# A change to a kernel

A Trainium2 kernel in raw Bass. Each change is traced through the code before it is run; then its result is given, and at the end why.

## The inputs

From the reference program:

~~~python
D_MODEL = 1024
BATCH = 1
SEQ = 256
DEPTH = 2
N_META = 16
N_MIXERS = 2
RMS_EPS = 1e-6
MLA_HEADS = 8
QK_NOPE = 128
QK_ROPE = 64
V_HEAD = 128
Q_LORA = 384
KV_LORA = 256
MLA_WIDTH = MLA_HEADS * V_HEAD
ROPE_BASE = 10000.0
Q_BLOCK = 128
MASK_VALUE = -1e30
LRU_WIDTH = 1024
LRU_BLOCKS = 4
LRU_BLOCK = LRU_WIDTH // LRU_BLOCKS
CONV_WIDTH = 4
LRU_C = 8.0
MEM_LEN = 256
HEAD_DIM = 64
SELF_WIDTH = 3 * D_MODEL // 4
N_MOBA_HEADS = SELF_WIDTH // HEAD_DIM
N_DIFF_HEADS = SELF_WIDTH // (2 * HEAD_DIM)
N_MEM_HEADS = 4
MEM_WIDTH = N_MEM_HEADS * HEAD_DIM
A_IN = 3 * SELF_WIDTH + MEM_WIDTH
B_IN = SELF_WIDTH + MEM_WIDTH
D_FF = 4 * D_MODEL
MOBA_BLOCK = 256
MOBA_TOPK = 3
MOBA_Q_CHUNK = 32
ROPE_THETA = 10000.0
EPS = 1e-6
NEG = -1e30
N_A_LAYERS = DEPTH // 2
N_B_LAYERS = DEPTH - N_A_LAYERS
_drawn_inputs = setup_inputs
def setup_inputs(seed=0):
    out = dict(first_inputs(seed))
    for name, value in second_inputs(seed + 1).items():
        if name != "x":
            out[name + "_2"] = value
    return out
def setup_inputs(seed=0):
    import zlib
    import numpy as np
    out = dict(_drawn_inputs(seed))
    spreads = {}
    factors = {'a_norm_g': 8.0,
     'a_q_norm_g': 8.0,
     'a_kv_norm_g': 8.0,
     'b_norm_g': 8.0,
     'b_b_rg': 8.0,
     'b_b_ig': 8.0,
     'final_norm_g': 4.003,
     'a_norm_attn_2': 2.676,
     'a_subln_2': 3.959,
     'a_mem_norm_2': 8.0,
     'a_norm_mlp_2': 3.228,
     'kv_norm_2': 8.0,
     'b_norm_attn_2': 8.0,
     'b_mem_norm_2': 8.0,
     'b_norm_mlp_2': 11.733,
     'final_norm_2': 8.831}
    for name, (base, spread) in spreads.items():
        noise = np.random.default_rng([zlib.crc32(name.encode()), seed]).standard_normal(out[name].shape)
        drawn = base * np.exp(spread * noise) if base else spread * noise
        out[name] = __import__('jax').numpy.asarray(drawn.astype(out[name].dtype))
    for name, factor in factors.items():
        out[name] = (out[name] * factor).astype(out[name].dtype)
    return out
~~~

## The kernel

This version passes the check below. Parts that the changes do not touch are left out, as marked.

~~~python
from collections import deque
from contextlib import ExitStack
import numpy as np
import concourse.bass as bass
from concourse import mybir
F32 = mybir.dt.float32
F32R = mybir.dt.float32r
ACT = mybir.ActivationFunctionType
ALU = mybir.AluOpType
AX_X = mybir.AxisListType.X
P = 128
D = 1024
DT = D // P
SEQ = 256
META = 16
T1 = META + SEQ
EPS = 1e-6
NEG = -1e30
CHUNK = 2048
PAD = 3
HEADS, NOPE, ROPE, Q_LORA, KV_LORA = 8, 128, 64, 384, 256
DIFF_HEADS, MOBA_HEADS, MEM_HEADS, DH = 6, 12, 4, 64
# ... lines 23 to 37 left out
def chunk_order():
    order = [("a_in", 0, i) for i in range(5)]
    order += [("a_uq", 0, 0), ("a_uq", 0, 2), ("a_ukv", 0, 0), ("a_ukv", 0, 1)]
    order += [("a_in", 0, 5), ("a_in", 0, 6), ("a_uq", 0, 1)]
    order += [("a_out", 0, i) for i in range(4)]
    order += [("b_in", 0, i) for i in range(4)] + [("b_gates", 0, i) for i in range(2)]
    order += [("b_in", 0, i) for i in range(4, 8)] + [("mem", 1, i) for i in range(2)]
    order += [("b_out", 0, i) for i in range(4)]
    order += [("mem", 0, i) for i in range(2)]
    for layer in range(2):
        order += [("in2", layer, i) for i in (9, 0, 3, 6, 1, 4, 7, 2, 5, 8)]
        order += [("out2", layer, i) for i in range(4)]
        for kind, quarter in UP_DOWN:
            order += [(kind, layer, 4 * quarter + i) for i in range(4)]
    return order
# ... lines 53 to 57 left out
VEC_AT, _n = {}, 0
for _name, _k in VECTORS:
    VEC_AT[_name] = _n
    _n += _k
# ... lines 62 to 98 stand in the diff
    def take(self):
        return self.free.popleft()
    def give(self, buffer, tokens):
        self.free.append((buffer, tokens))
def program(nc, stream, xT, memT, vecs, consts, out):
    ctx = ExitStack()
    with ctx:
        def sb(name, shape, dt=F32):
# ... lines 107 to 114 stand in the diff
        w_lo = [sb(f"weights_lo{i}", [P, HALF], F32R) for i in range(N_SPLIT)]
        operands = Buffers([(sb(f"operand_hi{i}", [P, DT, T1], F32R), sb(f"operand_lo{i}", [P, DT, T1], F32R))
                            for i in range(N_OPERAND)])
        temps = Buffers([sb(f"temp{i}", [P, 656]) for i in range(N_TEMP)])
# ... lines 119 to 129 left out
        ident = const[:, C_IDENT:C_IDENT + P]
# ... lines 131 to 134 left out
        def vcol(name, i=0):
            return vec[:, VEC_AT[name] + i:VEC_AT[name] + i + 1]
        def region(start, *shape):
            n = int(np.prod(shape))
            assert start + n <= ARENA
            ap = arena[:, start:start + n]
            if len(shape) == 2:
# ... lines 142 to 176 stand in the diff
            n = state["loaded"]
            if n == len(order):
                return
            state["loaded"] += 1
            kt, w = SHAPES[order[n][0]]
            size = kt * w
            pieces = [(0, size, raw_sems[n % N_RAW])]
            if n == 0:
# ... lines 185 to 208 stand in the diff
            n, half = divmod(state["split"], 2)
# ... lines 210 to 219 stand in the diff
                self.n = n = state["used"]
                assert order[n][0] == kind and order[n][1] == layer, (order[n], kind, layer)
                state["used"] += 1
                self.index = order[n][2]
                self.by_inputs, self.kh, self.wh = halves_of(kind, self.index)
                self.begun = -1
            def begin(self, half):
                if half == self.begun:
                    return
                self.begun = half
                while state["split"] < min(2 * self.n + half + N_SPLIT, 2 * len(order)):
                    split_next()
            def part(self, k, c0, c1):
                half, k, c = (k // self.kh, k % self.kh, c0) if self.by_inputs else (c0 // self.wh, k, c0 % self.wh)
                self.begin(half)
                s, a = (2 * self.n + half) % N_SPLIT, k * self.wh + c
                return (w_hi[s][:, a:a + c1 - c0], w_lo[s][:, a:a + c1 - c0], split_tokens[self.n, half, k])
            def done(self, half, token):
                split_free[(2 * self.n + half) % N_SPLIT] = [token]
        waiting_steps = deque()
        def background(stage, rate=1):
            waiting_steps.append((stage, rate))
# ... lines 242 to 251 stand in the diff
        class Operand:
            def __init__(self):
                (self.hi_t, self.lo_t), self.free = operands.take()
                self.ready, self.read = {}, []
                self.base = 0
            def hi(self, k, t0, t1):
                return self.hi_t[:, k, t0:t1]
            def lo(self, k, t0, t1):
                return self.lo_t[:, k, t0:t1]
            def give(self):
                operands.give((self.hi_t, self.lo_t), self.read)
        def split_tile(op, k, src, gain, after, n=1):
            T = src.shape[-1]
            hi, lo = op.hi_t[:, k:k + n, 0:T], op.lo_t[:, k:k + n, 0:T]
            if len(src.shape) == 2:
                hi, lo = op.hi_t[:, k, 0:T], op.lo_t[:, k, 0:T]
            if gain is None:
                t1 = activate(hi, src, ACT.Copy, [after, op.free])
                t2 = tt(lo, src, hi.bitcast(F32), ALU.subtract, [after, op.free, t1])
            else:
                t1 = activate(hi, src, ACT.Copy, [after, op.free], scale=gain)
                t2 = stt(lo, src, gain, hi.bitcast(F32), ALU.mult, ALU.subtract, [after, op.free, t1])
            for i in range(n):
                op.ready[k + i] = [t1, t2]
            return [t1, t2]
        def three(out, w_h, w_l, x_h, x_l, first, last, after, signal, shared=False):
            matmul(out, w_h, x_h, first, False, after, shared=shared)
            matmul(out, w_h, x_l, False, False, shared=shared)
            return matmul(out, w_l, x_h, False, last, signal=signal, shared=shared)
# ... lines 281 to 287 stand in the diff
        def project(kind, layer, op, T, evacuate, t0=0, base=0, hold=False):
            chunk = Chunk(kind, layer)
            kt, w = SHAPES[kind]
            per = 2 if 2 * T <= 512 else 1
            groups = []
            def product(bank, free, m, j, ks):
                for k in ks:
                    w_h, w_l, ready = chunk.part(k, m * P, (m + 1) * P)
                    last = k == kt - 1
                    token = three(bank[:, j * T:(j + 1) * T], w_h, w_l,
                                  op.hi(base + k, t0, t0 + T), op.lo(base + k, t0, t0 + T),
                                  k == 0, last, [ready, free, op.ready[base + k]],
                                  k == ks[-1], shared=chunk.by_inputs)
                return token
            def finished(m0, bank, token):
                view = bank[:, 0:per * T].rearrange("p (n t) -> p n t", n=per)
                held.append((evacuate, chunk.index * (w // P) + m0, view, token, bank))
                if not hold:
                    release()
            if chunk.by_inputs:
                taken = [banks.take() for _ in range(w // P)]
                for half in range(2):
# ... lines 310 to 327 left out
        def project_tokens(kind, layer, op, starts, evacuate, base=0):
            chunk = Chunk(kind, layer)
            kt, w = SHAPES[kind]
            def product(o, t0, c0, c1, ks, free):
                for k in ks:
                    w_h, w_l, ready = chunk.part(k, c0, c1)
# ... lines 334 to 338 left out
            if chunk.by_inputs:
                taken = [banks.take() for _ in starts]
                for half in range(2):
                    for i, (bank, free) in enumerate(taken):
                        token = product(bank[:, 0:w], starts[i], 0, w, range(half * chunk.kh, (half + 1) * chunk.kh),
                                        free)
                        if half:
                            banks.give(bank, evacuate(i, 0, bank[:, 0:w], token))
                        step()
                    chunk.done(half, token)
            else:
                for c0 in range(0, w, chunk.wh):
                    for i, t0 in enumerate(starts):
# ... lines 352 to 355 left out
                    chunk.done(c0 // chunk.wh, token)
            op.read = [token]
        class SquareSum:
            def __init__(self):
                (self.acc, self.free), self.token = temps.take(), None
                self.read = []
            def add(self, src, after):
                n, T = (1, src.shape[-1]) if len(src.shape) == 2 else (src.shape[1], src.shape[2])
                acc = self.acc[:, 0:n * T]
                if n > 1:
                    acc = acc.rearrange("p (n t) -> p n t", n=n)
# ... lines 367 to 373 stand in the diff
                    v = v.rearrange("p (n t) -> p n t", n=n)
# ... lines 375 to 380 stand in the diff
                    self.token = tt(self.acc[:, 0:T], self.acc[:, 0:T], self.acc[:, T:2 * T], ALU.add,
                                    [self.token])
                    self.n = 1
                return self.acc, self.token
            def give(self, read):
                temps.give(self.acc, read)
        def rstd_row(temp, token, n_features, T, row, after):
            bank, free = banks.take()
            t1 = matmul(bank[:, 0:T], ones, temp[:, 0:T], True, True, [token, free], True)
            t2 = ts(row, bank[:, 0:T], 1.0 / n_features, ALU.mult, [t1, after], EPS, ALU.add)
            banks.give(bank, [t2])
            t3 = activate(row, row, ACT.Sqrt, [t2])
            return t1, recip(row, row, [t3])
        def rstd_col(temp, token, n_features, starts, col, after):
            bank, free = banks.take()
            for i, t0 in enumerate(starts):
                t1 = matmul(bank[:, i:i + 1], temp[:, t0:t0 + P], ones[:, 0:1], True, True, [token, free],
                            i == len(starts) - 1)
            t2 = ts(col, bank[:, 0:len(starts)], 1.0 / n_features, ALU.mult, [t1, after], EPS, ALU.add)
            banks.give(bank, [t2])
            t3 = activate(col, col, ACT.Sqrt, [t2])
            return t1, recip(col, col, [t3])
        SWAP = [(r + 16) % 32 for r in range(32)]
        def rope(out, psum, n, T, cos_row, sin_row, token, after):
            a, free_a = temps.take()
            b, free_b = temps.take()
            ap = a[:, 0:n * T].rearrange("p (n t) -> p n t", n=n)
            bp = b[:, 0:n * T].rearrange("p (n t) -> p n t", n=n)
# ... lines 409 to 415 stand in the diff
            temps.give(a, [t5])
            temps.give(b, [t5])
            return [t1], [t5]
        def softmax(prob, psum, scale, mask_ap, token, free, stats, j):
            qn = psum.shape[0]
# ... lines 421 to 428 stand in the diff
            else:
                t1 = reduce(top, psum, ALU.max, [token, free])
                t2 = ts(neg, top, -scale, ALU.mult, [t1])
                t3 = activate(prob, psum, ACT.Exp, [t2, free], scale=scale, bias=neg, accum=total)
                freed = [t1, t3]
            t4 = recip(inv, total, [t3])
            return freed, [t3], [t4], inv
        x_sems = [semaphore(f"x_landed{i}") for i in range(4)]
# ... lines 437 to 444 stand in the diff
            load_next()
        CONST_IN = load(const[:], consts[:, 0:C_LAM], load_sem["constants"])
        lam_in = region(10700, 256)
        LAM_IN = load(lam_in, consts[:, C_LAM:N_CONST], load_sem["lambda"])
        R, RQ, CR, SR, RKV = (rows[:, i, :] for i in range(5))
# ... lines 450 to 455 left out
        for k in range(DT):
            landed = [X_IN[k // 2], VEC_IN]
            split_tile(op, k, x[:, k, :], vcol("a_norm_g", k), landed)
            if k % 2:
                split_first(k // 2)
        for k in range(DT):
            sum_x.add(x[:, k, :], X_IN[k // 2])
        lat_tokens, kr_tokens, gate_tokens = [], [], []
        def statistics_a():
            nonlocal R_READY, ROPE_READY
            temp, t = sum_x.total()
# ... lines 467 to 469 left out
            ROPE_READY = [t1, tt(SR, sin, R, ALU.mult, [R_READY])]
# ... lines 471 to 473 left out
        def evacuate_a_in(m, psum, token):
# ... lines 475 to 481 left out
            if m == 5:
                freed, done = rope(kr, psum, 1, T1, CR, SR, token, ROPE_READY)
# ... lines 484 to 517 left out
        POS_SCALE, NEG_SCALE = L[4], L[5]
# ... lines 519 to 521 left out
        for _ in range(2):
# ... lines 523 to 525 left out
        def statistics_latents():
# ... lines 527 to 535 left out
            ROPE_READY = [t1, tt(SR, sin, RQ, ALU.mult, [RQ_READY, kr_tokens])]
# ... lines 537 to 560 left out
        PROB_AT = [0, META, META + META + P]
# ... lines 562 to 640 left out
        FENCE = everything()
        next_op = Operand()
        sum_x = SquareSum()
        def residual_then_split(T, t0, op, gain, total):
            add = add_to_residual(T, t0)
            def evacuate(m, psum, token):
                freed = add(m, psum, token)
                n = psum.shape[1]
                if gain is not None:
                    for i in range(n):
                        split_tile(op, m + i, x[:, m + i, t0:t0 + T], vcol(gain, m + i), freed)
                total.add(x[:, m:m + n, t0:t0 + T] if n > 1 else x[:, m, t0:t0 + T], freed)
                return freed
            return evacuate
        for _ in range(4):
            project("a_out", 0, y_op, T1, residual_then_split(T1, 0, next_op, "b_norm_g", sum_x))
        y_op.give()
        U = T1 + PAD
        u = region(0, 8, U)
        a_gate = region(0, 8, U)
        uc, rg = region(2200, 8, T1), region(4376, 8, T1)
        ig, silu_b = region(6552, 8, T1), region(8728, 8, SEQ)
        def statistics_b():
            nonlocal R_READY
# ... lines 665 to 671 stand in the diff
            t0 = tt(u[:, m, PAD:U], psum[:, 0, :], R, ALU.mult, [token, R_READY, FENCE])
            c = uc[:, m, :]
            t1 = activate(c, u[:, m, 0:T1], ACT.Identity, [t0, t_pad, FENCE], scale=vcol("b_conv_w", m),
                          bias=vcol("b_conv_b", m))
            for j in range(1, 4):
                t1 = stt(c, u[:, m, j:j + T1], vcol("b_conv_w", 8 * j + m), c, ALU.mult, ALU.add, [t1])
            uc_tokens[m] = t1
            split_tile(uc_op, m, c, None, t1)
            return [t0]
        def evacuate_gate_b(m, psum, token):
            m, n = m - 8, psum.shape[1]
            row = R[:, META:T1].unsqueeze(1).to_broadcast([P, n, SEQ])
            t1 = tt(silu_b[:, m:m + n, :], psum, row, ALU.mult, [token, R_READY, FENCE])
# ... lines 685 to 689 left out
        for _ in range(3):
            project("b_in", 0, next_op, T1, evacuate_u)
        def block_gates(bias, dst, tokens):
            chunk = Chunk("b_gates", 0)
            for m in range(8):
                bank, free = banks.take()
                for k in (2 * (m // 2), 2 * (m // 2) + 1):
                    w_h, w_l, ready = chunk.part(k, P * (m % 2), P * (m % 2) + P)
# ... lines 698 to 708 left out
        def recurrence():
            conv_done = list(uc_tokens.values())
            a_tokens, th_tokens, in_tokens, sqrt_tokens = {}, {}, {}, {}
# ... lines 712 to 714 left out
            for m in range(8):
                th_tokens[m] = activate(th[m], rg[:, m, :], ACT.Tanh, [rg_tokens[m], LRU_READY, in_tokens[m],
                                                                       uc_op.ready[m]],
                                        scale=POS_SCALE[:, m:m + 1])
            yield
            for m in range(8):
                a_tokens[m] = activate(a_gate[:, m, 0:T1], rg[:, m, :], ACT.Exp,
                                       [rg_tokens[m], conv_done, LRU_READY], scale=NEG_SCALE[:, m:m + 1])
                sq_token = activate(rg[:, m, :], a_gate[:, m, 0:T1], ACT.Square, [a_tokens[m], th_tokens[m]])
                th_tokens[m] = stt(th[m], rg[:, m, :], 1.0, th[m], ALU.add, ALU.mult, [sq_token, th_tokens[m]])
                if m == 3:
                    yield
            yield
            for m0 in (0, 4):
                mult = uc[:, m0:m0 + 4, :]
                t = activate(mult, mult, ACT.Sqrt, [th_tokens[m] for m in range(m0, m0 + 4)])
                for m in range(m0, m0 + 4):
                    sqrt_tokens[m] = t
                yield
            while len(gate_tokens) < 8:
                yield
            silu = activate(silu_b, silu_b, ACT.Silu, list(gate_tokens.values()))
            for m in range(8):
# ... lines 738 to 745 stand in the diff
                if m % 2:
                    yield
        MEM_KV = [(region(6656, 2, SEQ), region(7168, 2, SEQ)),
                  (mem_kv[:, 0:512].rearrange("p (n t) -> p n t", n=2),
                   mem_kv[:, 512:1024].rearrange("p (n t) -> p n t", n=2))]
        R_MEM, MEM_COL = RKV[:, 0:SEQ], cols[:, 4:6]
        starts2 = (0, P)
        mem_in = memT.rearrange("(k p) t -> p k t", p=P)
        mem_tokens = {}
        MEM_READY = []
        def split_memory(layer, gain, total):
            op = Operand()
            for i in range(4):
# ... lines 759 to 771 stand in the diff
            MK, MV = MEM_KV[layer]
            def evacuate_mk(m, psum, token):
                row = R_MEM.unsqueeze(1).to_broadcast([P, 2, SEQ])
                mem_tokens["k", layer] = tt(MK, psum, row, ALU.mult, [token, MEM_READY, FENCE])
                return [mem_tokens["k", layer]]
            def evacuate_mv(i, c0, psum, token):
                mem_tokens["v", layer, i] = activate(MV[:, i, :], psum, ACT.Copy, [token, MEM_READY, FENCE],
                                                     scale=cols[:, 4 + i:5 + i])
# ... lines 780 to 784 left out
        def statistics_memory():
            temp, t = sum_mem.total()
            t_pe1, t1 = rstd_row(temp, t, D, SEQ, R_MEM, [FENCE])
            t_pe2, t2 = rstd_col(temp, t, D, starts2, MEM_COL, [FENCE])
            sum_mem.give([t_pe1, t_pe2])
            MEM_READY.extend([t1, t2])
        background(recurrence())
        for _ in range(4):
# ... lines 793 to 798 left out
        FENCE = everything()
        xs = x[:, :, META:T1]
        mem_op = split_memory(0, "a_mem_norm_2", None)
        sum_x = SquareSum()
        for _ in range(4):
# ... lines 804 to 828 left out
        scale = DH ** -0.5
# ... lines 830 to 886 left out
        def head_pairs(n_heads, qt, kt_, v_of, causal, q_after, v_after, y_first):
# ... lines 888 to 901 left out
            for h in range(n_heads + 2):
                if h < n_heads:
                    while causal and ("v", 1, h // 4) not in tokens2:
                        yield
                    prob, free = temps.take()
                    stats, sfree = small.take()
                    done = score_tile(prob, free, stats, sfree, qt[:, h // 2, :], kt_[:, h // 2, :], DH * (h % 2),
                                      TILES if causal else FULL_TILES, causal, q_after(h // 2))
                    normed = normalize(prob, done)
                    small.give(stats, normed)
                    scored.append((h, prob, normed))
                    yield
                if turned:
                    outputs(*turned.popleft())
                if 1 <= h <= n_heads:
                    hh, prob, normed = scored.popleft()
                    turned.append((hh, *transposed(prob, normed, causal)))
                yield
        sums = lru[:, 48:60]
        def differential_attention():
            scored, turned, squared = deque(), deque(), []
            def outputs(h, pt, t_pt):
# ... lines 924 to 926 left out
                matmul(o[:, 0:P], pt[:, 0:P], vv[:, 0, cs], True, True, [ofree, t_pt, v_after])
                matmul(o[:, P:SEQ], pt[:, P:SEQ], vv[:, 0, cs], True, False)
                t3 = matmul(o[:, P:SEQ], pt[:, SEQ:SEQ + P], vv[:, 1, cs], False, True, signal=True)
                temps.give(pt, [t3])
# ... lines 931 to 941 stand in the diff
                        yield
                    parts = []
                    for c in range(2):
                        prob, free = temps.take()
                        stats, sfree = small.take()
                        after = [tokens2["q", h], tokens2["k", h]]
                        parts.append((prob, stats, score_tile(prob, free, stats, sfree, q[:, h, :], kk[:, h, :],
                                                              DH * c, TILES, True, after)))
                        if c == 0:
                            yield
                    (p_0, s_0, d_0), (p_1, s_1, d_1) = parts
                    merged = []
                    for j in range(2):
                        (tp0, ti0, inv0, at, nk), (tp1, ti1, inv1, _, _) = d_0[j], d_1[j]
                        t1 = ts(p_1[:, at:at + nk], p_1[:, at:at + nk], inv1, ALU.mult, [tp1, ti1, SMALL_READY],
                                NEG_LAMBDA, ALU.mult)
                        merged.append(stt(p_0[:, at:at + nk], p_0[:, at:at + nk], inv0, p_1[:, at:at + nk],
                                          ALU.mult, ALU.add, [tp0, ti0, t1]))
                    small.give(s_0, merged)
                    small.give(s_1, merged)
                    temps.give(p_1, merged)
# ... lines 963 to 966 left out
                if 1 <= h <= DIFF_HEADS:
                    hh, prob, merged = scored.popleft()
# ... lines 969 to 971 left out
            t2 = activate(sums, sums, ACT.Sqrt, [t1])
# ... lines 973 to 984 left out
        def mlp(layer, x_op, R_row, statistics, after_sum, total_ready):
            hidden = {}
            down_sums = [banks.take() for _ in range(4)]
            def up(quarter, before=None):
                u_op = hidden[quarter] = Operand()
                def evacuate(m, psum, token):
# ... lines 991 to 995 left out
                    t2 = activate(v, v, ACT.Square, [t1])
# ... lines 997 to 1030 left out
        for layer in range(2):
# ... lines 1032 to 1037 left out
            background(head_pairs(MEM_HEADS, qm, MK, lambda i, h, MV=MV: MV[:, i, h * DH:(h + 1) * DH], False,
                                  lambda p, layer=layer: [tokens2["qm"], mem_tokens["k", layer]],
                                  lambda h, layer=layer: [mem_tokens["v", layer, 0], mem_tokens["v", layer, 1]], 6),
                       rate=2)
            if layer == 1:
                attention = head_pairs(MOBA_HEADS, q, kk, lambda i, h: vv[:, i, h * DH:(h + 1) * DH], True,
                                       lambda p: [tokens2["q", p], tokens2["k", p]],
                                       lambda h: [tokens2["v", 0, h // 4], tokens2["v", 1, h // 4]], 0)
            else:
                attention = differential_attention()
# ... lines 1048 to 1059 left out
            FENCE = everything()
            op = Operand()
            sum_x = SquareSum()
            gain = "a_norm_mlp_2" if layer == 0 else "b_norm_mlp_2"
# ... lines 1064 to 1074 left out
            if layer == 0:
# ... lines 1076 to 1079 left out
                for k in range(DT):
                    split_tile(kv_op, k, xs[:, k, :], vcol("kv_norm_2", k), x_tokens[k])
# ... lines 1082 to 1084 left out
            FENCE = everything()
            tokens2.clear()
        temp, t = sum_x.total()
        t_pe, R_READY = rstd_row(temp, t, D, SEQ, RC, [FENCE])
        for k in range(DT):
            x_tokens[k] = activate(xs[:, k, :], xs[:, k, :], ACT.Copy, [x_tokens[k], FENCE],
                                   scale=vcol("final_norm_2", k))
        out_sem = semaphore("output_written")
        stores = []
        row = RC.unsqueeze(1).to_broadcast([P, 2, SEQ])
        for k in (0, 2, 4):
            stores.append((k, 2, [tt(xs[:, k:k + 2, :], xs[:, k:k + 2, :], row, ALU.mult,
                                     [R_READY, x_tokens[k], x_tokens[k + 1]])]))
            if k == 2:
                for kp in (6, 7):
                    v = xs[:, kp, :]
# ... lines 1101 to 1119 stand in the diff
        @block.vector
        def _(e):
            dve.emit(e)
        @block.tensor
        def _(e):
            pe.emit(e)
        @block.gpsimd
        def _(e):
            pool.emit(e)
def rope_order():
    return [(p % 32) // 16 * 32 + 16 * (p // 32) + p % 16 for p in range(64)]
def rope_columns(first, n_heads, stride):
    return np.concatenate([first + h * stride + np.array(rope_order()) for h in range(n_heads)])
def shape_constants():
    c = np.zeros((P, N_CONST), np.float32)
    c[:, C_IDENT:C_IDENT + P] = np.eye(P, dtype=np.float32)
    c[:, C_ONES:C_ONES + P] = 1.0
    i = np.arange(P)
    c[:, C_MASK + 144:C_MASK + 272] = np.where(i[None, :] <= i[:, None], 0.0, NEG).astype(np.float32)
    inv = (np.float32(10000.0) ** (-np.arange(0, 64, 2, dtype=np.float32) / np.float32(64))).astype(np.float32)
    ang = (np.arange(T1, dtype=np.float32)[:, None] * inv[None, :]).astype(np.float64)
# ... lines 1141 to 1145 left out
def kernel(**inputs):
# ... lines 1147 to 1171 left out
    order = chunk_order()
    stream = np.zeros((len(order), P, CHUNK), np.float32)
# ... lines 1174 to 1183 left out
        for half in range(2):
# ... lines 1185 to 1202 left out
~~~

## The check

Each version is built for the chip and then run in the instruction-level simulator with its race detector on. The run must end, and the outputs must be finite and agree with the reference within bounds. A version can fail by a data race, a semaphore race, a deadlock, NaN or inf, wrong values, a read of memory that it has not written, or a refusal by the build. The simulator fills memory that was never written with NaN and refuses most reads of bytes that still belong to an earlier tile. The race detector takes semaphore waits and drains, with what follows from them, as order. Queue order serves between TensorE's matmuls and transposes, except in the row-tile case below; on another engine it does not order a compute instruction's write after an earlier compute instruction's read, whatever the distance. It also counts as data races, when nothing orders them, two engines on one PSUM bank and 32-partition quadrant, reads included; two matmuls from different row tiles of one tiling mode into one bank and quadrant; and two Pool instructions in which different Q7 cores both read or both write the same 16 partitions, the cores being counted from each operand's start partition. A wait on an engine's compute instruction covers its earlier compute instructions. Most reads of SBUF or PSUM bytes last written under another tensor's name are refused, padding included.

## Change 1, to the kernel above

~~~diff
--- before.py
+++ after.py
@@ -62,37 +62,154 @@
 N_VEC = _n
 C_IDENT, C_ONES, C_MASK, C_COS, C_SIN, C_LAM = 0, 128, 256, 528, 800, 1072
 N_CONST = 1072 + 4 * DH
+class Instruction:
+    def __init__(self, queue, number, issue, after, cost, strand, signal, table, sem, value):
+        self.queue, self.number, self.issue, self.after = queue, number, issue, after
+        self.cost, self.strand, self.signal, self.table = cost, strand, signal, table
+        self.sem, self.value = sem, value
+        self.late = self.end = None
+class Fence:
+    def __init__(self, number):
+        self.number = number
+def flat(tokens):
+    if isinstance(tokens, (Instruction, Fence)):
+        yield tokens
+    elif tokens is not None:
+        for t in tokens:
+            yield from flat(t)
 class Queue:
-    def __init__(self, sem):
-        self.sem, self.count, self.items, self.waited = sem, 0, [], {}
-    def do(self, issue, after=(), signal=True):
-        need = {}
-        for token in flat(after):
-            if token[1] > max(self.waited.get(token[0].name, 0), need.get(token[0].name, (None, 0))[1]):
-                need[token[0].name] = token
-        for name, token in need.items():
-            self.waited[name] = token[1]
-        self.items.append((list(need.values()), issue, signal))
-        if signal:
-            self.count += 1
-        return (self.sem, self.count)
-    def last(self):
-        return [(self.sem, self.count)] if self.count else []
+    def __init__(self, plan, name, sem):
+        self.plan, self.name, self.sem = plan, name, sem
+        self.strand, self.order = "main", []
+        plan.queues.append(self)
+    def do(self, issue, after=(), signal=True, cost=0.1, strand=None, table=None, sem=None, value=None):
+        i = Instruction(self, len(self.plan.all), issue, list(flat(after)), cost, strand or self.strand,
+                        signal, table, sem, value)
+        self.plan.all.append(i)
+        return i
     def emit(self, engine):
-        for waits, issue, signal in self.items:
-            for sem, value in waits:
+        waited = {}
+        for i in self.order:
+            need = {}
+            for sem, value in self.plan.values(i.after):
+                if value > max(waited.get(sem.name, 0), need.get(sem.name, (None, 0))[1]):
+                    need[sem.name] = (sem, value)
+            for name, (sem, value) in need.items():
+                waited[name] = value
                 engine.wait_ge(sem, value)
-            instruction = issue(engine)
-            if signal:
-                instruction.then_inc(self.sem, 1)
-def flat(tokens):
-    if tokens is None:
-        return
-    if isinstance(tokens, tuple) and len(tokens) == 2 and isinstance(tokens[1], int):
-        yield tokens
-        return
-    for t in tokens:
-        yield from flat(t)
+            instruction = i.issue(engine)
+            if i.signal:
+                instruction.then_inc(i.sem, 16 if i.queue.name == "sp" or i.table == "dma" else 1)
+class Plan:
+    LATENCY, TABLE, WINDOW, DMA_START, DMA_TIME = 0.13, 1.3, 60, 1.9, 3.0
+    def __init__(self):
+        self.queues, self.all = [], []
+    def fence(self):
+        return Fence(len(self.all))
+    def values(self, tokens):
+        for t in tokens:
+            if isinstance(t, Instruction):
+                yield t.sem, t.value
+            else:
+                for q in self.queues:
+                    last = max((i.value for i in q.order if i.number < t.number and i.signal and i.sem is q.sem),
+                               default=0)
+                    if last:
+                        yield q.sem, last
+    def latest_starts(self):
+        clock = 0.0
+        for i in self.all:
+            if i.queue.name == "pe":
+                i.late = clock
+                clock += i.cost
+        for i in self.all:
+            if i.late is None:
+                i.late = 1e9
+        for i in reversed(self.all):
+            if i.late > 1e8:
+                i.late = clock
+            for t in i.after:
+                if isinstance(t, Instruction):
+                    t.late = min(t.late, i.late - t.cost - self.LATENCY)
+    def schedule(self):
+        self.latest_starts()
+        waiting = {q: [i for i in self.all if i.queue is q] for q in self.queues}
+        free = {q: 0.0 for q in self.queues}
+        table, dma_free = None, 0.0
+        pe = next(q for q in self.queues if q.name == "pe")
+        strands = {}
+        for i in waiting[pe]:
+            strands.setdefault(i.strand, deque()).append(i)
+        def heads():
+            return [s[0] for s in strands.values() if s]
+        def unit(i):
+            members = []
+            for j in strands[i.strand]:
+                members.append(j)
+                if j.signal:
+                    return members
+        done, lowest, prefix = 0, 0, [0.0]
+        while done < len(self.all):
+            while lowest < len(self.all) and self.all[lowest].end is not None:
+                prefix.append(max(prefix[-1], self.all[lowest].end))
+                lowest += 1
+            def ready(i):
+                at = 0.0
+                for t in i.after:
+                    if isinstance(t, Fence):
+                        if t.number > lowest:
+                            return None
+                        at = max(at, prefix[t.number])
+                    elif t.end is None:
+                        return None
+                    else:
+                        at = max(at, t.end)
+                return at + self.LATENCY
+            best = None
+            for q in self.queues:
+                for n, i in enumerate(heads() if q is pe else waiting[q][:self.WINDOW]):
+                    if q.name in ("sp", "pool") and n:
+                        break
+                    at = ready(i)
+                    if at is None:
+                        continue
+                    start = max(at, free[q])
+                    rank = i.late
+                    if q is pe:
+                        if any(ready(j) is None for j in unit(i)):
+                            continue
+                        rank = {"statistics": 0, "attention": 1}.get(i.strand, 2)
+                    if i.table not in (None, "dma", table):
+                        rank += self.TABLE
+                    key = (start, rank, i.number)
+                    if best is None or key < best[0]:
+                        best = (key, q, n, i, start)
+            _, q, n, i, start = best
+            if q is pe:
+                for j in unit(i):
+                    free[pe] = j.end = max(free[pe], ready(j)) + j.cost
+                    pe.order.append(j)
+                    strands[i.strand].popleft()
+                    done += 1
+                continue
+            waiting[q].pop(n)
+            q.order.append(i)
+            if i.table not in (None, "dma", table):
+                table = i.table
+                start += self.TABLE
+            free[q] = i.end = start + i.cost
+            if q.name == "sp" or i.table == "dma":
+                dma_free = i.end = max(start + self.DMA_START, dma_free) + self.DMA_TIME * i.cost / 0.1
+            done += 1
+        for q in self.queues:
+            count = 0
+            for i in q.order:
+                if i.sem is None:
+                    i.sem = q.sem
+                    count += i.signal
+                    i.value = count
+def columns(ap):
+    return int(np.prod(ap.shape[1:]))
 class Buffers:
     def __init__(self, buffers):
         self.free = deque((b, []) for b in buffers)
@@ -107,8 +224,8 @@
             return ctx.enter_context(nc.sbuf_tensor(name, shape, dt))
         def semaphore(name):
             return ctx.enter_context(nc.semaphore(name))
-        pe, act, dve, pool = (Queue(semaphore(f"{n}_done")) for n in ("pe", "act", "dve", "pool"))
-        sp_items = []
+        plan = Plan()
+        pe, act, dve, pool, sp = (Queue(plan, n, semaphore(f"{n}_done")) for n in ("pe", "act", "dve", "pool", "sp"))
         N_RAW, N_SPLIT, N_OPERAND, N_TEMP = 3, 6, 3, 7
         raw = [sb(f"weights_raw{i}", [P, CHUNK]) for i in range(N_RAW)]
         w_hi = [sb(f"weights_hi{i}", [P, HALF], F32R) for i in range(N_SPLIT)]
@@ -142,35 +259,42 @@
                 ap = ap.rearrange("p (a b) -> p a b", a=shape[0])
             return ap
         def matmul(out, lhsT, rhs, start, stop, after=(), signal=False, shared=False):
+            cost = columns(rhs) * (4.2e-4 if rhs.dtype == F32R else 1.7e-3)
             return pe.do(lambda e: e.matmul(out, lhsT, rhs, start=start, stop=stop, skip_group_check=shared),
-                         after, signal)
+                         after, signal, cost)
         def transpose(out, in_, n, after=(), signal=False):
-            return pe.do(lambda e: e.transpose(out, in_, ident[0:n, 0:n]), after, signal)
+            return pe.do(lambda e: e.transpose(out, in_, ident[0:n, 0:n]), after, signal, 1.7e-3 * n)
+        SETS = {ACT.Exp: "exp", ACT.Silu: "silu", ACT.Sigmoid: "sigmoid", ACT.Tanh: "exp", ACT.Sqrt: "sqrt"}
         def activate(out, in_, func, after, scale=1.0, bias=0.0, accum=None):
+            cost = 0.08 + 8.5e-4 * columns(out) + (0.1 if accum is not None or isinstance(scale, bass.AP) else 0)
             if accum is None:
-                return act.do(lambda e: e.activation(out, in_, func, bias=bias, scale=scale), after)
-            return act.do(lambda e: e.activation(out, in_, func, bias=bias, scale=scale, accum_out=accum), after)
+                return act.do(lambda e: e.activation(out, in_, func, bias=bias, scale=scale), after, cost=cost,
+                              table=SETS.get(func))
+            return act.do(lambda e: e.activation(out, in_, func, bias=bias, scale=scale, accum_out=accum), after,
+                          cost=cost, table=SETS.get(func))
+        def on_dve(out, issue, after, rate=1.0):
+            return dve.do(issue, after, cost=0.07 + 1.05e-3 * rate * columns(out))
         def tt(out, a, b, op, after):
-            return dve.do(lambda e: e.tensor_tensor(out, a, b, op), after)
+            return on_dve(out, lambda e: e.tensor_tensor(out, a, b, op), after)
         def ts(out, a, s1, op0, after, s2=None, op1=None):
             if op1 is None:
-                return dve.do(lambda e: e.tensor_scalar(out, a, s1, None, op0), after)
-            return dve.do(lambda e: e.tensor_scalar(out, a, s1, s2, op0, op1), after)
+                return on_dve(out, lambda e: e.tensor_scalar(out, a, s1, None, op0), after)
+            return on_dve(out, lambda e: e.tensor_scalar(out, a, s1, s2, op0, op1), after)
         def stt(out, a, s, b, op0, op1, after):
-            return dve.do(lambda e: e.scalar_tensor_tensor(out, a, s, b, op0, op1), after)
+            return on_dve(out, lambda e: e.scalar_tensor_tensor(out, a, s, b, op0, op1), after, 1.2)
         def reduce(out, in_, op, after, negate=False):
-            return dve.do(lambda e: e.tensor_reduce(out, in_, AX_X, op, negate=negate), after)
+            return on_dve(in_, lambda e: e.tensor_reduce(out, in_, AX_X, op, negate=negate), after)
         def recip(out, in_, after):
-            return dve.do(lambda e: e.reciprocal(out, in_), after)
+            return on_dve(out, lambda e: e.reciprocal(out, in_), after, 5.5)
         def copy(out, in_, after):
-            return dve.do(lambda e: e.tensor_copy(out, in_), after)
+            return on_dve(out, lambda e: e.tensor_copy(out, in_), after)
         def everything():
-            return pe.last() + act.last() + dve.last() + pool.last()
+            return plan.fence()
         order = chunk_order()
         PIECES = 4
         raw_sems = [semaphore(f"weights_landed{i}") for i in range(N_RAW)]
         piece_sems = [semaphore(f"first_weights_landed{i}") for i in range(PIECES)]
-        split_tokens = {}
+        split_tokens, arrived = {}, {}
         raw_free, split_free = [[] for _ in range(N_RAW)], [[] for _ in range(N_SPLIT)]
         state = {"loaded": 0, "split": 0, "used": 0}
         def load_next():
@@ -185,24 +309,28 @@
                 step = size // PIECES
                 pieces = [(i * step, (i + 1) * step, piece_sems[i]) for i in range(PIECES)]
             for a, b, sem in pieces:
-                sp_items.append((raw_free[n % N_RAW], raw[n % N_RAW][:, a:b], stream[n, :, a:b], sem))
-        def split_columns(n, a, b, landed):
+                r = n % N_RAW
+                dst, src = raw[r][:, a:b], stream[n, :, a:b]
+                value = 16 if n == 0 else 16 * (n // N_RAW + (r != 0))
+                arrived[n, a] = sp.do(lambda e, dst=dst, src=src: e.dma_start(dst, src), raw_free[r],
+                                     cost=0.1 * (b - a) / CHUNK, sem=sem, value=value)
+        def split_columns(n, a, b, in_raw):
             kind, _, index = order[n]
             by_inputs, kh, wh = halves_of(kind, index)
             half, size = a // (kh * wh), kh * wh
             s = (2 * n + half) % N_SPLIT
             src = raw[n % N_RAW][:, a:b]
             hi, lo = w_hi[s][:, a - half * size:b - half * size], w_lo[s][:, a - half * size:b - half * size]
-            t_hi = activate(hi, src, ACT.Copy, [landed, split_free[s]])
-            tokens = [t_hi, tt(lo, src, hi.bitcast(F32), ALU.subtract, [landed, t_hi, split_free[s]])]
+            t_hi = activate(hi, src, ACT.Copy, [in_raw, split_free[s]])
+            tokens = [t_hi, tt(lo, src, hi.bitcast(F32), ALU.subtract, [in_raw, t_hi, split_free[s]])]
             for k in range((a - half * size) // wh, (b - half * size) // wh):
                 split_tokens[n, half, k] = tokens
             return tokens
         def split_first(i):
             size = int(np.prod(SHAPES[order[0][0]])) // PIECES
-            tokens = split_columns(0, i * size, (i + 1) * size, (piece_sems[i], 16))
+            tokens = split_columns(0, i * size, (i + 1) * size, arrived[0, i * size])
+            raw_free[0] = raw_free[0] + tokens
             if i == PIECES - 1:
-                raw_free[0] = tokens
                 state["split"] = 2
                 load_next()
         def split_next():
@@ -210,10 +338,9 @@
             state["split"] += 1
             size = int(np.prod(SHAPES[order[n][0]])) // 2
             r = n % N_RAW
-            landed = (raw_sems[r], 16 * (n // N_RAW + (r != 0)))
-            tokens = split_columns(n, half * size, (half + 1) * size, landed)
+            tokens = split_columns(n, half * size, (half + 1) * size, arrived[n, 0])
+            raw_free[r] = tokens + (raw_free[r] if half else [])
             if half:
-                raw_free[r] = tokens
                 load_next()
         class Chunk:
             def __init__(self, kind, layer):
@@ -242,10 +369,12 @@
         def step():
             if waiting_steps:
                 stage, rate = waiting_steps[0]
+                pe.strand = "attention"
                 for _ in range(rate):
                     if next(stage, "end") == "end":
                         waiting_steps.popleft()
-                        return
+                        break
+                pe.strand = "main"
         def finish_background():
             while waiting_steps:
                 step()
@@ -281,7 +410,9 @@
         held = []
         def release(before=None):
             if before is not None:
+                pe.strand = "statistics"
                 before()
+                pe.strand = "main"
             while held:
                 evacuate, m, view, token, bank = held.pop(0)
                 banks.give(bank, evacuate(m, view, token))
@@ -367,7 +498,7 @@
                 if self.token is None:
                     self.n, self.T = n, T
                     self.token = activate(acc, src, ACT.Square, [after, self.free])
-                    return
+                    return self.token
                 sq, free = temps.take()
                 v = sq[:, 0:n * T]
                 if n > 1:
@@ -375,6 +506,7 @@
                 t1 = activate(v, src, ACT.Square, [after, free])
                 self.token = tt(acc, acc, v, ALU.add, [t1, self.token])
                 temps.give(sq, [self.token])
+                return t1
             def total(self):
                 T = self.T
                 if self.n == 2:
@@ -409,7 +541,7 @@
             cb = cos_row.unsqueeze(1).to_broadcast([P, n, T])
             sb_ = sin_row.unsqueeze(1).to_broadcast([P, n, T])
             t1 = activate(ap, psum, ACT.Copy, [token, free_a])
-            t2 = dve.do(lambda e: e.stream_shuffle(b[:, 0:n * T], a[:, 0:n * T], SWAP), [t1, free_b])
+            t2 = on_dve(b[:, 0:n * T], lambda e: e.stream_shuffle(b[:, 0:n * T], a[:, 0:n * T], SWAP), [t1, free_b])
             t3 = tt(bp, bp, sb_, ALU.mult, [t2, after])
             t4 = tt(ap, ap, cb, ALU.mult, [t2, after])
             t5 = tt(out, ap, bp, ALU.add, [t3, t4, after])
@@ -421,8 +553,8 @@
             top, neg = stats[0:qn, 4 * j:4 * j + 1], stats[0:qn, 4 * j + 1:4 * j + 2]
             total, inv = stats[0:qn, 4 * j + 2:4 * j + 3], stats[0:qn, 4 * j + 3:4 * j + 4]
             if mask_ap is not None:
-                t1 = dve.do(lambda e: e.tensor_tensor_reduce(prob, psum, mask_ap, scale, 3.0 * NEG, ALU.add,
-                                                             ALU.max, top), [token, free])
+                t1 = on_dve(prob, lambda e: e.tensor_tensor_reduce(prob, psum, mask_ap, scale, 3.0 * NEG, ALU.add,
+                                                                   ALU.max, top), [token, free])
                 t2 = ts(neg, top, -1.0, ALU.mult, [t1])
                 t3 = activate(prob, prob, ACT.Exp, [t2], bias=neg, accum=total)
                 freed = [t1]
@@ -437,8 +569,7 @@
         load_sem = {n: semaphore(f"{n}_landed") for n in ("vectors", "constants", "lambda")}
         x_in = xT.rearrange("(k p) t -> p k t", p=P)
         def load(dst, src, sem, after=()):
-            act.do(lambda e: e.dma_start(dst, src).then_inc(sem, 16), after, signal=False)
-            return (sem, 16)
+            return act.do(lambda e: e.dma_start(dst, src), after, cost=0.07, table="dma", sem=sem, value=16)
         VEC_IN = load(vec[:], vecs, load_sem["vectors"])
         X_IN = [load(x[:, 2 * i:2 * i + 2, :], x_in[:, 2 * i:2 * i + 2, :], x_sems[i]) for i in range(4)]
         for _ in range(N_RAW):
@@ -665,7 +796,7 @@
             temp, t = sum_x.total()
             t_pe, R_READY = rstd_row(temp, t, D, T1, R, [FENCE])
             sum_x.give([t_pe])
-        t_pad = dve.do(lambda e: e.memset(u[:, :, 0:PAD], 0.0), [FENCE])
+        t_pad = on_dve(u[:, :, 0:PAD], lambda e: e.memset(u[:, :, 0:PAD], 0.0), [FENCE])
         uc_op = Operand()
         uc_tokens, rg_tokens, ig_tokens, gate_tokens = {}, {}, {}, {}
         def evacuate_u(m, psum, token):
@@ -738,8 +869,8 @@
                 a, inp = a_gate[:, m, 0:T1], ig[:, m, :]
                 t1 = tt(inp[:, 1:T1], inp[:, 1:T1], th[m][:, 1:T1], ALU.mult, [sqrt_tokens[m], in_tokens[m]])
                 h_out = rg[:, m, :]
-                t2 = dve.do(lambda e, h_out=h_out, a=a, inp=inp: e.tensor_tensor_scan(
-                    h_out, a, inp, 0.0, ALU.mult, ALU.add), [t1, th_tokens[m]])
+                t2 = on_dve(h_out, lambda e, h_out=h_out, a=a, inp=inp: e.tensor_tensor_scan(
+                    h_out, a, inp, 0.0, ALU.mult, ALU.add), [t1, th_tokens[m]], 1.2)
                 temp, free = temps.take()
                 t3 = tt(temp[:, 0:SEQ], rg[:, m, META:T1], silu_b[:, m, :], ALU.mult, [t2, free, silu])
                 temps.give(temp, split_tile(y_op, m, temp[:, 0:SEQ], None, t3))
@@ -759,13 +890,13 @@
                 temp, free = temps.take()
                 v = temp[:, 0:2 * SEQ].rearrange("p (n t) -> p n t", n=2)
                 sem = semaphore(f"memory{layer}_landed{i}")
-                sp_items.append((free, v, mem_in[:, 2 * i:2 * i + 2, :], sem))
+                src = mem_in[:, 2 * i:2 * i + 2, :]
+                in_temp = sp.do(lambda e, v=v, src=src: e.dma_start(v, src), free, cost=0.025, sem=sem, value=16)
                 read = []
                 for j in range(2):
-                    read += split_tile(op, 2 * i + j, v[:, j, :], vcol(gain, 2 * i + j), [(sem, 16)])
+                    read += split_tile(op, 2 * i + j, v[:, j, :], vcol(gain, 2 * i + j), in_temp)
                 if total is not None:
-                    total.add(v, (sem, 16))
-                    read.append(act.last())
+                    read.append(total.add(v, in_temp))
                 temps.give(temp, read)
             return op
         def memory_keys_values(layer, op, before=None):
@@ -931,11 +1062,13 @@
                 t4 = copy(o_tok[:, :, cs], o[:, 0:SEQ].rearrange("p (n t) -> p n t", n=2), [t3, FENCE])
                 banks.give(o, [t4])
                 junk, jfree = temps.take()
+                read = []
                 for i in range(2):
                     t5 = activate(junk[:, i * P:(i + 1) * P], o_tok[:, i, cs], ACT.Square, [t4, jfree],
                                   accum=sums[:, 6 * i + h:6 * i + h + 1])
-                squared.append(t5)
-                temps.give(junk, [t5])
+                    read.append(t5)
+                squared.extend(read)
+                temps.give(junk, read)
             for h in range(DIFF_HEADS + 2):
                 if h < DIFF_HEADS:
                     while ("v", 1, h // 2) not in tokens2:
@@ -1101,19 +1234,15 @@
                     t1 = pool.do(lambda e, v=v: e.tensor_tensor(v, v, RC, ALU.mult), [R_READY, x_tokens[kp]])
                     stores.append((kp, 1, [t1]))
         stores.sort(key=lambda s: s[0] if s[0] < 6 else s[0] - 3.5)
+        for k, n, tokens in stores:
+            dst, src = out[k * P:(k + n) * P, :].rearrange("(n p) t -> p n t", p=P), xs[:, k:k + n, :]
+            sp.do(lambda e, dst=dst, src=src: e.dma_start(dst, src), tokens, sem=out_sem, value=0)
+        plan.schedule()
         block = ctx.enter_context(nc.Block())
         @block.sync
-        def _(sp):
-            for waits, dst, src, sem in sp_items:
-                for s, v in flat(waits):
-                    sp.wait_ge(s, v)
-                sp.dma_start(dst, src).then_inc(sem, 16)
-            for k, n, tokens in stores:
-                for s, v in tokens:
-                    sp.wait_ge(s, v)
-                sp.dma_start(out[k * P:(k + n) * P, :].rearrange("(n p) t -> p n t", p=P), xs[:, k:k + n, :]) \
-                  .then_inc(out_sem, 16)
-            sp.wait_ge(out_sem, 16 * len(stores))
+        def _(e):
+            sp.emit(e)
+            e.wait_ge(out_sem, 16 * len(stores))
         @block.scalar
         def _(e):
             act.emit(e)
~~~

### Trace

1. The hunks, in order.
- `Instruction`, `Fence`, `Queue`, `Plan`: instructions are recorded, then ordered per engine. ACT and DVE pick within a window of 60; PE picks among strands main, attention and statistics; SP and Pool stay in order. Semaphore values are assigned after ordering.
- Setup: one more semaphore, `sp_done`; `sp_items` goes.
- Helpers gain costs; `everything()` becomes a fence.
- `load_next`, `split_columns`, `split_first`, `split_next`: DMA tokens in `arrived`; `raw_free` accumulates.
- `step`, `release`: strand names.
- `SquareSum.add` returns its Square token.
- `rope`, `softmax`, the pad memset and the scan go through `on_dve`.
- `load`: an ACT DMA with its own semaphore and value 16.
- `split_memory`: DMA via `sp.do`, reads listed.
- Differential attention: both Squares are listed in `squared` and in the release of `junk`.
- Stores move to `sp.do`; `plan.schedule()` runs before the Block.

2. Semaphore values. `schedule` ends with `if i.sem is None: i.sem = q.sem; count += i.signal; i.value = count`. DMAs carry their own sem and stay out of the count. `emit` walks the same `q.order` and increments by 16 for `sp` or table "dma", else by 1. A wait for an ACT compute instruction's value therefore passes once it and its compute predecessors in emitted order finish. Instructions recorded earlier but emitted later are no longer covered. This is the main hazard.

3. Can the schedule stop with `best` None? Every `after` names lower-numbered instructions. The lowest unscheduled ACT or DVE instruction is at the front of its list, inside the window. SP and Pool heads likewise depend on lower numbers. On PE, `unit(i)` also needs every member up to the next signalled one ready. In `project`, `chunk.part` calls `begin` before the first matmul, so the splits precede the unit; the last k is signalled. The statistics matmuls signal at the end, and the value product signals on its third matmul. No printed unit depends on its own member through another engine. The emitted orders follow one simulated timeline, so no cyclic wait arises.

4. Raw weights. First trips: n=0 uses four piece semaphores at 16; n=1 and n=2 have value 16*(0+1)=16; n=3 has 16*(1+0)=16 on `raw_sems[0]`, its first increment there. n=4 gives 32. `split_first` adds eight tokens over four pieces before n=3 is loaded. Later, half 0 sets `raw_free[r] = tokens` and half 1 adds its own, so load n+3 waits for all four readers. Is the next increment ordered after each wait on load n? Yes, because those readers are the waiters. For the last chunks `load_next` returns with nothing to load.

5. Split slots. Half h may be split up to 2n+half+5, whose slot is that of 2n+half-1, released by `done` with the last PE token. Main-strand order is preserved in `pe.order`, so that token still covers the earlier matmuls. `op.read = [token]` holds for the same reason.

6. Is a temp reader lost by the reordering? In `rope`, t5 follows t3 and t4, and t4 follows t2. In `SquareSum.add`, sq is freed by the add that follows its Square. In `split_memory`, `read` has both split pairs and the Square, replacing `act.last()`. In differential attention, `junk` is freed by both Squares, and `squared` now holds both per head. `small.give(s_1, merged)` follows t1, which read inv1. These close.

7. The recurrence. `a_gate` shares region(0, 8, U) with `u`; its Exp waits on `conv_done`, all eight chains, each ending after its Identity read. `rg` is overwritten by Square only after `a_tokens[m]` and `th_tokens[m]`, both its readers. The Tanh waits on `in_tokens[m]` and `uc_op.ready[m]`. The Sqrt waits on four th tokens, and the scan on t1 and `th_tokens[m]`. No implicit ACT order is needed.

8. Fences. `values(Fence)` takes, per queue, the largest value among signalled instructions with a lower number. Since values rise in emitted order, that covers all of them. An instruction after the fence that lacks it may move forward, but the printed writes to u, c, silu_b, MK, MV and, after a `FENCE`, the statistics rows name FENCE themselves or follow one that does. For `x`, the residual adder's own waits are left out.

9. PE strands and PSUM. Does moving attention ahead of main share a bank? Each bank comes from `banks.take()` with its release tokens, and matmuls wait on `free`. Printed evacuations return every PSUM reader: rope t1, softmax [t1] or [t1, t3], gate t1. In the unmasked softmax ACT's t3 follows DVE's t1 through t2, so ACT and DVE do not meet in that bank. The Trainium skill says matmuls start and complete in program order, so within a strand accumulation order is kept; units are contiguous.

10. Constants and vectors. `rstd_row` reads `ones` without naming CONST_IN; the first call's arguments are left out. Later statistics stay in strand order, so a PE wait taken there still precedes them. The memory splits read `vcol` with only `in_temp`, but their operand slot was recycled from earlier PE reads, which follow splits that waited on VEC_IN.

11. Legality. `columns` needs `.shape`, matmul costs need `.dtype`, and both exist on slices and handles. The instructions are those of before; DMA issue on ACT and SP is unchanged. Stores carry value 0 and are never used as tokens, and the final `wait_ge(out_sem, 16 * len(stores))` remains.

12. Weighing. The riskiest new access is the DMA of chunk n+3 into `raw` while ACT and DVE may read the two halves of chunk n in either order. `raw_free[r] = tokens + (raw_free[r] if half else [])` closes it. What remains is a left-out evacuation that hands back only its last ACT or DVE token, which would be a data race; no printed line shows one. A pass is forecast.

Verdict before the run: it passes the check (chance of passing: 73 in 100).

### Result

The version passed the check.

## Why change 1 passed

A near version failed with a data race:

~~~text
RaceCondition: Single-core race (core 0)
WRITE(temp5) without proper synchronization with prior op WRITE(temp5) which is Activation instruction #367, but this WRITE is only synchronized with Activation instructions through #366.
Prior Instruction I-1153 : ACT Activation out=[dt.float32@temp5_set:[[656, 128], [1, 128]], dt.float32@lru_scales_set+48:[[64, 128], [1, 1]]] in=[dt.float32@arena_set+5120:[[10960, 128], [1, 128]], 0, 1, 0] func=ActivationFunctionType.Square  update:S[act_done]++1
[cut]
~~~

From that version to this one:

~~~diff
--- before.py
+++ after.py
@@ -1063,9 +1063,11 @@
                 banks.give(o, [t4])
                 junk, jfree = temps.take()
+                read = []
                 for i in range(2):
                     t5 = activate(junk[:, i * P:(i + 1) * P], o_tok[:, i, cs], ACT.Square, [t4, jfree],
                                   accum=sums[:, 6 * i + h:6 * i + h + 1])
-                squared.append(t5)
-                temps.give(junk, [t5])
+                    read.append(t5)
+                squared.extend(read)
+                temps.give(junk, read)
             for h in range(DIFF_HEADS + 2):
                 if h < DIFF_HEADS:
~~~

The near version broke at the release of `junk` in differential attention. Two ACT Squares write its two halves, `junk[:, i * P:(i + 1) * P]` for i = 0 and 1, and neither names the other. The old `Queue` emitted ACT instructions in recorded order, so the second Square's token also covered the first. `Plan.schedule` may now emit either first, because it picks within a window of 60 by `(start, rank, i.number)`, and `i.value` follows the emitted order.

The near version kept `temps.give(junk, [t5])`, the last recorded Square only. Its run shows a later write to `temp5` synchronized with ACT through #366, while the Square on `temp5`, #367, was still open. That Square writes 128 columns from column 0 of `temp5`, with its accumulator at `lru_scales_set+48`, the first column of `sums = lru[:, 48:60]`. As the column is `6 * i + h`, it is the i = 0 Square of h = 0, and it was emitted after its partner, whose token the wait through #366 covers.

Here `read.append(t5)` collects both, and `temps.give(junk, read)` makes the next user wait for the larger value. `squared.extend(read)` lists both for the later reader of `sums`, whose wait stands in left-out lines. The deciding rule comes from the code and the message: of an engine's own compute instructions, a wait on its semaphore covers only those emitted up to that value.

On a chip. No chip run of this version is shown, and a pass in the simulator leaves that open.

The trace in hindsight. The forecast was right. Step 2 named the deciding hazard, and step 6 closed it at the right place: "`junk` is freed by both Squares, and `squared` now holds both per head". Step 12 called the raw weight buffer the riskiest access; it is closed by the quoted `raw_free[r]` line, but the near version shows that a small slip at `junk` was enough to break the kernel.

Recounted: value 16 for n = 1, 2 and 3, 32 for n = 4; eight tokens from four pieces; slot 2n+half-1 modulo 6. Step 8 is too broad: `values` also asks `i.sem is q.sem`, so a fence does not wait for the DMAs, which carry their own semaphores; they are covered only through the instructions that wait for them. Step 10 is too broad as well: the final `rstd_row` is called outside `release`, so its matmul is recorded on the main strand, not on the statistics strand.

Steps 8, 10 and 12 left doubts on unprinted lines: the residual adder's waits, the first `rstd_row` arguments and evacuations that might return one token. The pass settles these for the one order that `plan.schedule()` emitted; other orders are not run.

To carry over. When a change lets a scheduler reorder one engine's instructions, check every buffer release that names only the last of several independent accesses which the scheduler can swap: each must be covered, by listing it or an instruction that follows it, since the last recorded may be emitted first.
